# A change to a kernel

A Trainium2 kernel in Tile. Each change is traced through the code before it is run; then its result is given, and at the end why.

## The inputs

From the reference program:

~~~python
D_MODEL = 1024
BATCH = 1
SEQ = 256
DEPTH = 4
GRID_W = 64
CTX_LEN = 256
N_MIXERS = 3
N_ATTN_LAYERS = (DEPTH + 2) // N_MIXERS
N_RWKV_LAYERS = (DEPTH + 1) // N_MIXERS
N_POOL_LAYERS = DEPTH // N_MIXERS
N_MOD = 6
EPS = 1e-6
N_HEADS = 16
N_KV_HEADS = 4
HEAD_DIM = D_MODEL // N_HEADS
GQA_REP = N_HEADS // N_KV_HEADS
Q_WIDTH = N_HEADS * HEAD_DIM
KV_WIDTH = N_KV_HEADS * HEAD_DIM
QKV_WIDTH = Q_WIDTH + 2 * KV_WIDTH
ROPE_THETA = 10000.0
Q_BLOCK = 128
RWKV_HEAD = 64
RWKV_HEADS = D_MODEL // RWKV_HEAD
DECAY_LORA = 64
ICLR_LORA = 64
GATE_LORA = 160
GN_EPS = RWKV_HEAD * 1e-5
N_DIRS = 2
POOL_WINDOWS = (2, 4, 8, 16)
POOL_GROUP = D_MODEL // len(POOL_WINDOWS)
D_FF = 4 * D_MODEL
kernel_name = "hybrid_attn_rwkv7_pool_dit"
~~~

The reference program's inputs, by name, type and shape:

~~~text
x: float32 [1, 256, 1024]
c: float32 [1, 1024]
ctx: float32 [1, 256, 1024]
c_ctx: float32 [1024]
w_mod: float32 [4, 1024, 6144]
b_mod: float32 [4, 6144]
norm1_g: float32 [4, 1024]
norm2_g: float32 [4, 1024]
mlp_w_in: float32 [4, 1024, 4096]
mlp_w_out: float32 [4, 4096, 1024]
attn_w_qkv: float32 [2, 1024, 1536]
attn_q_gain: float32 [2, 64]
attn_k_gain: float32 [2, 64]
attn_w_o: float32 [2, 1024, 1024]
rwkv_mu: float32 [1, 6, 1024]
rwkv_w_rkv: float32 [1, 3, 1024, 1024]
rwkv_w0: float32 [1, 2, 1024]
rwkv_w1: float32 [1, 2, 1024, 64]
rwkv_w2: float32 [1, 2, 64, 1024]
rwkv_a0: float32 [1, 2, 1024]
rwkv_a1: float32 [1, 2, 1024, 64]
rwkv_a2: float32 [1, 2, 64, 1024]
rwkv_g1: float32 [1, 1024, 160]
rwkv_g2: float32 [1, 160, 1024]
rwkv_k_k: float32 [1, 1024]
rwkv_k_a: float32 [1, 1024]
rwkv_r_k: float32 [1, 1024]
rwkv_ln_g: float32 [1, 1024]
rwkv_ln_b: float32 [1, 1024]
rwkv_w_o: float32 [1, 1024, 1024]
pool_w: float32 [1, 4, 256, 256]
pool_scale: float32 [1, 1024]
~~~

## The kernel

This version passes the check below. Parts that the changes do not touch are left out, as marked.

~~~python
import numpy as np
import concourse.bass as bass
import concourse.tile as tile
from concourse import mybir
from contextlib import ExitStack, contextmanager
F32 = mybir.dt.float32
F32R = mybir.dt.float32r
AF = mybir.ActivationFunctionType
ALU = mybir.AluOpType
PSUM = bass.MemoryType.PSUM
D = 1024
T = 256
NT = 512
EPS = 1e-6
STREAMS = ((0, T), (T, NT))
TABLES = "natural_log_exp_and_others"
class Kern:
    def __init__(self, ctx, tc, d):
        self.ctx, self.tc, self.nc, self.d = ctx, tc, tc.nc, d
        nc = tc.nc
        P = lambda n, b, **k: ctx.enter_context(tc.tile_pool(name=n, bufs=b, **k))
        nc.scalar.preload_act_table_set(TABLES)
# ... lines 23 to 26 left out
        vp = self.const.tile([128, d["vecs"].shape[1]], F32, name="vecs_sb")
# ... lines 28 to 42 left out
        self.eps = self.const.tile([128, 1], F32, name="eps_sb")
        nc.vector.memset(self.eps, EPS)
        cc = self.v["c"]
        e = self.const.tile([128, 8, 2], F32, name="sil")
# ... lines 47 to 49 left out
        self.sc = self.const.tile([128, 8, 32], F32, name="sc_sb")
        nc.vector.memset(self.sc, 0.0)
        nc.vector.tensor_mul(self.sc[:, :, 0:2], cc, e)
        self.pick = self.const.tile([128, 2, 32], F32, name="pick")
# ... lines 54 to 56 left out
        self.pick4 = self.const.tile([128, 2], F32, name="pick4")
        nc.vector.tensor_reduce(self.pick4, self.c["ident"].rearrange("p (j s) -> p s j", j=4)[:, 0:2],
                                axis=mybir.AxisListType.X, op=ALU.add)
    def stream_tiles(self, dt):
        self.x = [self.const.tile([128, NT], dt, name=f"x{k}", tag=f"x{k}") for k in range(8)]
        self.ssum, self.sqr = [self.const.tile([128, NT], dt, name=n, tag=n) for n in ("ssum", "sqr")]
    def in_turn(self, insts):
        for p, q in zip(insts, insts[1:]):
            self.tc.add_manual_dep(q.ins, p.ins.name, mybir.DependencyInfo(mybir.DependencyClass.NoSync, mybir.DependencyReason.DATA),
                                   reason="in_turn")
    def ordered(self, on, steps):
        traced = self.nc.cur_bb.bb.instructions
        n = len(traced)
        steps()
        for i in list(traced[n:]) if on else ():
            if i.engine in IN_ORDER:
                if i.engine in self.last:
                    self.tc.add_manual_dep(i, self.last[i.engine].name, mybir.DependencyInfo(mybir.DependencyClass.NoSync,
                                           mybir.DependencyReason.DATA), reason="ordered")
                self.last[i.engine] = i
    def pool(self, name, bufs=1, **k):
        return self.tc.tile_pool(name=name, bufs=bufs, **k)
    def load_consts(self, pool, group):
        pack = pool.tile([128, self.d["c_" + group].shape[1]], F32, name="c_" + group)
        self.nc.sync.dma_start(pack, self.d["c_" + group])
        off = 0
        for name, w in CONSTS[group]:
            self.c[name] = pack[:, off:off + w]
            off += w
    @contextmanager
    def tables_after(self, inst):
        with self.tc.issue_after(inst.ins):
            load = self.nc.scalar.preload_act_table_set(TABLES)
        with self.tc.issue_after(load.ins):
            yield
    @contextmanager
    def weights(self, name, nraw):
        with ExitStack() as st:
            P = lambda n, b, **k: st.enter_context(self.pool(name + n, b, **k))
            self.wraw, self.tmp = P("_raw", nraw), P("_tmp", 2)
            self.psa, self.psq = P("_psa", 2, space=PSUM), P("_psq", 1, space=PSUM)
            yield
    @contextmanager
    def products(self, name, n, split, pieces=1):
        self.split, self.pieces, self.ring = split, pieces, []
        with self.pool(name, n, space=PSUM) as self.psm, self.pool(name + "_sp", split) as self.wsp:
            yield
    def mods_queue(self, layers):
        steps = [(i, g, k) for i in layers for g in range(3) for k in range(8)]
        self.todo, self.coming = steps[8:24], steps[24:]
        self.mods = {}
    def fill(self, n):
        for _ in range(min(n, len(self.todo))):
            self.mods_step(*self.todo.pop(0))
    def sums(self, n):
        for _ in range(min(n, len(self.coming))):
            self.mods_step(*self.coming.pop(0))
    def need(self, i, g):
        while self.todo and self.todo[0] <= (i, g, 7):
            self.fill(1)
        return self.mods[i]
    def park(self):
        for k in range(8):
            self.nc.sync.dma_start(self.d["x_keep"][:, k], self.x[k])
        self.stream_tiles(F32R)
    def unpark(self):
        self.stream_tiles(F32)
        for k in range(8):
            self.nc.sync.dma_start(self.x[k], self.d["x_keep"][:, k])
    def opening(self, c, A, p, out, rows):
        nc, m = self.nc, self.mods[0]["mod"]
        raw = self.wraw.tile([128, 8, 256], F32, name="wraw", tag="wraw")
# ... lines 129 to 142 left out
    def mods_step(self, i, g, k):
        nc = self.nc
        if (g, k) == (0, 0):
            m = self.modp.tile([128, 48, 2], F32, name="mod", tag="mod")
# ... lines 147 to 149 left out
        raw = self.wraw.tile([128, 2048], F32, name="wraw", tag="wraw")
        nc.sync.dma_start(raw, self.d["w_mod"][i, k * 128:(k + 1) * 128, g * 2048:(g + 1) * 2048])
        if i == 0:
            if k == 0:
                self.mps = self.psq.tile([128, 512], F32, name="mps", tag="mps")
# ... lines 155 to 157 left out
        else:
            if k == 0:
                self.acc = [self.accp.tile([128, 2048], F32, name=f"acc{s}", tag=f"acc{s}") for s in range(2)]
# ... lines 161 to 166 left out
            if k == 7:
                self.mps = self.psq.tile([128, 512], F32, name="mps", tag="mps")
# ... lines 169 to 174 left out
        mrow = self.tmp.tile([128, 512], F32, name="mrow", tag="mrow", bufs=1)
        pT = self.psq.tile([128, 4, 4, 32], F32, name="mpT", tag="mps")
# ... lines 177 to 187 left out
        A = r[f"A{n}"] = self.modp.tile([128, 8, 2], F32, name=f"A{n}", tag=f"A{n}")
# ... lines 189 to 191 left out
    def load(self, src):
        n = src.shape[1]
        raw = self.wraw.tile([128, 2, 8, 128], F32, name="wraw", tag="wraw")[:, :, :src.shape[2]]
        self.nc.sync.dma_start(raw[:, :n], src)
        return [raw[:, j] for j in range(n)]
    def split_tiles(self):
        if len(self.ring) < self.split:
            self.ring.append([self.wsp.tile([128, 8, 128], F32R, name="w" + z, tag="w" + z) for z in "HL"])
        else:
            self.ring.append(self.ring.pop(0))
        return self.ring[-1]
    def split_w(self, raw, tiles=None, pieces=None):
        nc, pieces = self.nc, pieces or self.pieces
        n = raw.shape[1]
        h, l = [z[:, :n] for z in tiles or self.split_tiles()]
        for a in range(0, n, n // pieces):
            sl = slice(a, a + n // pieces)
            nc.scalar.copy(h[:, sl], raw[:, sl])
            nc.vector.tensor_sub(l[:, sl], raw[:, sl], h[:, sl].bitcast(F32))
        return h, l
    def mm3(self, ps, w, xs, nk=8):
        wh, wl = w
        n = 0
        for k in range(nk):
            xh, xl = xs(k)
            for a, b in ((wh, xh), (wl, xh), (wh, xl)):
                self.nc.tensor.matmul(ps, lhsT=a[:, k], rhs=b, start=(n == 0), stop=(n == 3 * nk - 1))
                n += 1
    def mm3s(self, ws, xs, parts, nk=8):
        out = [self.psm.tile([128, NT], F32, name="mm", tag="mm")[:, :parts[-1][1]] for _ in ws]
        for lo, hi in parts:
            for k in range(nk):
                xh, xl = [x[:, lo:hi] for x in xs(k)]
                for ps, (wh, wl) in zip(out, ws):
                    for z, (a, b) in enumerate(((wh, xh), (wl, xh), (wh, xl))):
                        self.nc.tensor.matmul(ps[:, lo:hi], lhsT=a[:, k], rhs=b, start=(k == z == 0), stop=(k == nk - 1 and z == 2))
        return out
    def rsqrt(self, ps, r, t):
        nc = self.nc
        nc.scalar.activation(r, ps, AF.Ln, bias=self.eps[:, 0:1])
        nc.scalar.activation(r, r, AF.Exp, scale=-0.5)
        nc.vector.scalar_tensor_tensor(t, r, -0.5, r, op0=ALU.mult, op1=ALU.mult)
        nc.vector.scalar_tensor_tensor(t, ps, EPS, t, op0=ALU.add, op1=ALU.mult)
        nc.vector.scalar_tensor_tensor(r, t, 1.5, r, op0=ALU.add, op1=ALU.mult)
    def add_square(self, k, lo, hi):
        nc = self.nc
        sq = self.ssum if k == 0 else self.sqr
        nc.scalar.square(sq[:, lo:hi], self.x[k][:, lo:hi])
        if 0 < k < 7:
            nc.vector.tensor_add(self.ssum[:, lo:hi], self.ssum[:, lo:hi], sq[:, lo:hi])
    def first_squares(self):
        for k in range(8):
            sq = self.ssum if k == 0 else self.sqr if k == 7 else self.tmp.tile([128, NT], F32, name="sq", tag="sq")
            self.nc.scalar.square(sq, self.x[k])
            if 0 < k < 7:
                self.nc.vector.tensor_add(self.ssum, self.ssum, sq)
    @staticmethod
    def parts(lo, hi):
        return [(max(a, lo) - lo, min(b, hi) - lo) for a, b in STREAMS if a < hi and b > lo]
    def rstd(self, s):
        a, b = STREAMS[s]
        if s == 0:
            self.roots = [self.tmp.tile([128, NT], F32, name=z, tag=z) for z in ("rstd", "rst")]
        ps = self.psa.tile([128, NT], F32, name="ssp", tag="aux")[:, :b - a]
        for z, sq in enumerate((self.ssum, self.sqr)):
            self.nc.tensor.matmul(ps, lhsT=self.c["meanD"], rhs=sq[:, a:b], start=(z == 0), stop=(z == 1))
        self.rsqrt(ps, *[z[:, a:b] for z in self.roots])
    def norm_chunk(self, k, s, H, L, A, B, lo, a, b):
        nc = self.nc
        t = self.tmp.tile([128, T], F32, name="nt", tag="nt")[:, :b - a]
        nc.vector.scalar_tensor_tensor(t, self.x[k][:, a + lo:b + lo], A[:, k, s:s + 1], self.roots[0][:, a:b],
                                       op0=ALU.mult, op1=ALU.mult)
        last = nc.scalar.activation(H[:, a:b], t, AF.Identity, bias=B[:, k, s:s + 1])
        nc.vector.scalar_tensor_tensor(L[:, a:b], t, B[:, k, s:s + 1], H[:, a:b].bitcast(F32), op0=ALU.add, op1=ALU.subtract)
        return last
    def norm_tiles(self, pool, bufs=8):
        return [[pool.tile([128, NT], F32R, name="h" + z, tag="h" + z, bufs=bufs) for z in "HL"] for k in range(8)]
    def norm_split(self, A, B, lo, hi, pool, bufs=8):
        out = self.norm_tiles(pool, bufs)
        for s, (a, b) in enumerate(self.parts(lo, hi)):
            for k in range(8):
                self.norm_end = self.norm_chunk(k, s, *out[k], A, B, lo, a, b)
        return out
    def resid(self, ps, G, o, s, final=True):
        a, b = STREAMS[s]
        self.nc.vector.scalar_tensor_tensor(self.x[o][:, a:b], ps, G[:, o, s:s + 1], self.x[o][:, a:b],
                                            op0=ALU.mult, op1=ALU.add)
        if final:
            self.add_square(o, a, b)
    def project(self, src, xs, G, lo, hi, final=True, nk=8, then=None):
        for o2 in range(4):
            raws = self.load(src(o2))
            tiles = [None, None]
            for parts in ([[p] for p in self.parts(lo, hi)] if final and o2 == 3 else [self.parts(lo, hi)]):
                p, q = parts[0][0], parts[-1][1]
                for j, raw in enumerate(raws):
                    if tiles[j] is None:
                        tiles[j] = self.split_w(raw), self.psm.tile([128, NT], F32, name="mm", tag="mm")
# ... lines 290 to 297 left out
    def mlp(self, i, lo, hi):
        nc, d = self.nc, self.d
        n = hi - lo
        with self.products(f"pm{i}", 4, 3), self.pool(f"mlp{i}") as pool:
# ... lines 302 to 309 left out
            for fb in range(4):
                u = []
                for o2 in range(4):
# ... lines 313 to 315 left out
                    for raw in raws:
                        if first:
                            ps = first.pop(0)
                        else:
                            w = self.split_w(raw, pieces=2 if fb == 0 and o2 == 1 else None)
                            ps = self.psm.tile([128, NT], F32, name="mm", tag="mm")
                            self.mm3(ps[:, :n], w, hx)
                        r = pool.tile([128, NT], F32, name="relu", tag="relu", bufs=2)
                        nc.scalar.activation(r[:, :n], ps[:, :n], AF.Relu)
                        u2 = pool.tile([128, NT], F32, name="usq", tag="usq", bufs=2)
                        nc.gpsimd.tensor_mul(u2[:, :n], r[:, :n], r[:, :n])
                        uH = pool.tile([128, NT], F32R, name="uH", tag="uH", bufs=10)
                        uL = pool.tile([128, NT], F32R, name="uL", tag="uL", bufs=10)
# ... lines 329 to 334 left out
    def pool_layer(self, i, j):
        nc, d = self.nc, self.d
        with self.products(f"pp{i}", 2, 2), self.pool(f"pool{i}") as pool, self.pool(f"pz{i}", 2, space=PSUM) as psz:
            self.load_consts(pool, "pool")
            m = self.need(i, 0)
            raw = self.wraw.tile([128, 2, 8, 128], F32, name="wraw", tag="wraw")
# ... lines 341 to 343 left out
            gs = pool.tile([128, 8, 2], F32, name="pgs")
# ... lines 345 to 347 left out
            for g in range(4):
                if g % 2 == 0:
                    w = [z.rearrange("p (g k a) c -> p g k (a c)", g=2, k=2) for z in self.split_w(raw[:, g // 2])]
                outs = [self.psm.tile([128, NT], F32, name="mm", tag="mm") for _ in range(2)]
                for s, (a, b) in enumerate(STREAMS):
                    ps = psz.tile([128, 2, 256], F32, name="z", tag="z")
# ... lines 354 to 361 left out
                    z = pool.tile([128, 2, 256], F32, name="z", tag="z", bufs=4)
# ... lines 363 to 370 left out
    def first_products(self, j, h):
        nc, d = self.nc, self.d
        A = self.modp.tile([128, 8, 2], F32, name="A0", tag="A0")
        m = self.modp.tile([128, 48, 2], F32, name="mod", tag="mod")
        self.mods[0] = dict(mod=m, B0=m[:, 0:8], G0=m[:, 16:24], B1=m[:, 24:32], G1=m[:, 40:48], A0=A)
        share = [self.psq.tile([128, 2, 256], F32, name="mps", tag="mps"), self.psa.tile([128, 8, 2, 2], F32, name="mpT", tag="aux"),
                 self.tmp.tile([128, 2, 256], F32, name="mrow", tag="mrow", bufs=1)]
# ... lines 378 to 380 left out
        pv = [self.psm.tile([128, 2, 256], F32, name="mm", tag="mm") for _ in range(2)]
        pk = [self.psm.tile([128, NT], F32, name="mm", tag="mm") for _ in range(2)]
        def op_d(k):
            next(steps[k])
        def op_w(n):
            if n == 1:
                raws[n] = self.wraw.tile([128, 8, 256], F32, name="wraw", tag="wraw")
                nc.sync.dma_start(raws[n], d["w_v"][j])
            else:
                raws[n] = self.load(d["w_qk"][j, (4, 0, 0)[n]])
        def op_s(n):
            w[n] = self.split_v(raws[n], parts[:2]) if n else [self.split_w(*z) for z in zip(raws[n], parts[2:])]
        def op_n(k):
            for s, (a, b) in enumerate(STREAMS):
                self.norm_chunk(k, s, *h[k], A, m[:, 0:8], 0, a, b)
        def op_k(k):
            hh, hl = h[k]
            for p, (wh, wl) in zip(pk, w[0]):
                for z, (x, y) in enumerate(((wh, hh), (wl, hh), (wh, hl))):
                    nc.tensor.matmul(p, lhsT=x[:, k], rhs=y, start=(k == z == 0), stop=(k == 7 and z == 2))
        def op_v(k):
            wh, wl = [x(k) for x in w[1]]
            for t in range(4):
                xh, xl = [x[:, t * 128:(t + 1) * 128] for x in h[k]]
                for z, (x, y) in enumerate(((xh, wh), (xl, wh), (xh, wl))):
                    nc.tensor.matmul(pv[t // 2][:, t % 2], lhsT=x, rhs=y, start=(k == z == t % 2 == 0), stop=(k == 7 and z == 2),
                                     skip_group_check=True)
# ... lines 408 to 411 left out
    def split_v(self, raw, tiles=(None, None), pieces=None):
        ws = [self.split_w(raw[:, 4 * z:4 * z + 4].rearrange("p k (a c) -> p (k a) c", c=128), tiles[z], pieces) for z in range(2)]
        return [lambda k, y=y: ws[k // 4][y][:, 2 * (k % 4):2 * (k % 4) + 2].rearrange("p a c -> p (a c)") for y in range(2)]
    def attn_layer(self, i, j, last):
        nc, d = self.nc, self.d
        nq = T if last else NT
        with ExitStack() as st:
# ... lines 419 to 421 left out
            gain = pool.tile([128, 2], F32, name="qkgain")
            nc.vector.tensor_scalar_mul(gain[:, 0:1], self.v["qk_gain"][:, j, 0:1], 0.125)
            nc.vector.tensor_copy(gain[:, 1:2], self.v["qk_gain"][:, j, 1:2])
            kS = [pool.tile([128, 2, 2, NT], F32R, name=f"k{z}") for z in "HL"]
            vn = pool.tile([128, 4, 256], F32, name="vn")
            def headnorm(ps, n, g, dst):
                sq = self.tmp.tile([128, NT], F32, name="sq", tag="sq")
                nc.scalar.square(sq[:, :n], ps[:, :n])
                p2 = self.psa.tile([128, NT], F32, name="hn", tag="aux")
                nc.tensor.matmul(p2[:, :n], lhsT=self.c["meanH"], rhs=sq[:, :n], start=True, stop=True)
                nc.vector.tensor_scalar_mul(dst[:, :n], ps[:, :n], gain[:, g:g + 1])
                pr = self.psa.tile([128, NT], F32, name="rot", tag="aux")
                nc.tensor.matmul(pr[:, :T], lhsT=self.c["rot"], rhs=dst[:, :T], start=True, stop=True)
                r, t = [self.tmp.tile([128, NT], F32, name=z, tag=z)[:, :n] for z in ("rstd", "rst")]
                self.rsqrt(p2[:, :n], r, t)
                t2 = pool.tile([128, T], F32, name="qr", tag="qr", bufs=1)
# ... lines 438 to 441 left out
            def halves(src, hf, n, H, L, both):
                x, y = [slice(64 * z, 64 * z + 64) for z in (hf, 1 - hf)]
                nc.scalar.copy(H[x, :n], src[x, :n])
                if both:
                    nc.scalar.copy(H[y, :n], src[x, :n])
                    nc.vector.tensor_sub(L[x, :n], src[x, :n], H[x, :n].bitcast(F32))
                nc.vector.tensor_sub(L[y, :n], src[x, :n], H[x, :n].bitcast(F32))
            def k_head(jj, ps):
                t = pool.tile([128, NT], F32, name="qT", tag="qT", bufs=2)
                headnorm(ps, NT, 1, t)
                for hf in range(2):
                    halves(t, hf, NT, kS[0][:, jj, hf], kS[1][:, jj, hf], True)
            def q_head(ps):
                t = pool.tile([128, NT], F32, name="qT", tag="qT", bufs=2)
                headnorm(ps, nq, 0, t)
                q = pool.tile([128, 2, nq], F32R, name="qS", tag="qS", bufs=6)
                for hf in range(2):
                    halves(t, hf, nq, q[:, hf], q[:, hf], False)
                self.fill(FILL["attn"][1])
                return q
            def q_product(raw):
                w = self.split_w(raw)
                ps = self.psm.tile([128, NT], F32, name="mm", tag="mm")
                self.mm3(ps[:, :nq], w, lambda k: (h[k][0][:, :nq], h[k][1][:, :nq]))
                return ps
# ... lines 467 to 488 left out
            if i:
# ... lines 490 to 494 left out
                raw = self.wraw.tile([128, 8, 256], F32, name="wraw", tag="wraw")
                nc.sync.dma_start(raw, d["w_v"][j])
                vw = self.split_v(raw, pieces=2)
                for t in range(4):
                    ps = self.psm.tile([128, NT], F32, name="mm", tag="mm")
# ... lines 500 to 507 left out
            for P in range(2):
# ... lines 509 to 512 left out
                oP = [[pool.tile([128, NT], F32R, name=f"h{z}", tag=f"h{z}", bufs=12) for z in "HL"] for r in range(4)]
                o += oP
                for qt in range(nq // 128):
                    self.fill(FILL["attn"][2])
                    k0, nk = (0, 4) if qt < 2 else (2, 2)
                    po = psx.tile([128, NT], F32, name="po", tag="po", bufs=1)
                    pts = []
                    for hf in range(2):
                        PT = hp.tile([128, 4, 4, 128], F32, name="PT", tag="PT", bufs=2)
                        for r in range(4):
                            ps = psx.tile([128, NT], F32, name="sc", tag="sc")
# ... lines 524 to 526 left out
                            mx = hp.tile([128, 1], F32, name="mx", tag="mx", bufs=4)
                            nc.vector.reduce_max(mx, ps[:, :nk * 128], axis=mybir.AxisListType.X, negate=True)
                            sm = hp.tile([128, 1], F32, name="sm", tag="sm", bufs=4)
                            p = hp.tile([128, NT], F32, name="p", tag="p", bufs=3)
# ... lines 531 to 533 left out
                            pt = self.psa.tile([128, 4, 128], F32, name="pt", tag="aux")
# ... lines 535 to 551 left out
    def rwkv_layer(self, i):
        nc, d, v = self.nc, self.d, self.v
        with self.pool("rwR", side="right") as R:
            with self.products("pr", 4, 2, 2), self.pool("rwM") as M:
                k, vv, r, hid, xr = self.rwkv_project(R, M, i)
            self.scope.close()
            G = self.need(i, 1)["G0"]
            with self.pool("rwW", side="right") as W, self.pool("ps_w", 1, space=PSUM, side="right") as psw:
                with self.pool("rwU") as U, self.pool("ps_u", 1, space=PSUM) as psu:
                    y = self.rwkv_scan(R, W, U, psw, psu, k, vv, r, hid, xr)
                self.scope.enter_context(self.weights("wb", 3))
                self.rwkv_output(R, W, psw, y, G)
    def rwkv_output(self, R, W, ps, y, G):
        nc, d = self.nc, self.d
        n = EARLY
        bank = lambda: ps.tile([128, NT], F32, name="pre", tag="pre", bufs=2)
        def early(o, w, parts):
            p = bank()
            lo, hi = STREAMS[parts[0]][0], STREAMS[parts[-1]][1]
            self.mm3(p[:, lo:hi], w, lambda kk: [x[:, lo:hi] for x in y[kk]], n)
            for st in parts:
                a, b = STREAMS[st]
                self.resid(p[:, a:b], G, o, st, False)
        def last(st):
            a, b = STREAMS[st]
            for o in range(8):
                p = bank()[:, a:b]
                self.mm3(p, end[o], lambda kk: [x[:, a:b] for x in y[7]], 1)
                self.resid(p, G, o, st)
            self.rstd(st)
        end, kept = [], []
        for o in range(8):
            raw = [W.tile([128, 4, 128], F32, name=n, tag=n) for n in (("tw", "cum"), ("iL", "E"))[o % 2]]
            w = [W.tile([128, 8, 128], F32R, name=n, tag=n, bufs=b) for n, b in (("KB", 2), ("AR", 3))]
# ... lines 586 to 594 left out
            if o == 0:
                for z, tag in enumerate(("key", "ta")):
                    t = W.tile([128, NT], F32, name=tag, tag=tag)
                    nc.sync.dma_start(t, d["w_ro_end"][:, z * NT:z * NT + NT])
                    H, L = [R.tile([128, NT], F32R, name="kvr", tag="kvr", bufs=24) for _ in range(2)]
# ... lines 600 to 606 left out
    def rwkv_project(self, R, M, i):
# ... lines 608 to 613 left out
        A, B = m["A0"], m["B0"]
        muk = M.tile([128, 2, 8], F32, name="muk")
        nc.vector.tensor_scalar_mul(muk[:, 0], v["mu"][:, 2], 0.5)
        nc.vector.tensor_scalar(muk[:, 1], v["mu"][:, 2], -1.0, 1.0, op0=ALU.mult, op1=ALU.add)
        hs = [M.tile([128, NT], F32, name="h", tag="h", bufs=8) for _ in range(8)]
        def normed(k, s):
            a, b = STREAMS[s]
            t = self.tmp.tile([128, T], F32, name="nt", tag="nt")
            nc.vector.scalar_tensor_tensor(t, self.x[k][:, a:b], A[:, k, s:s + 1], rs[:, a:b], op0=ALU.mult, op1=ALU.mult)
            nc.scalar.activation(hs[k][:, a:b], t, AF.Identity, bias=B[:, k, s:s + 1])
        def first_mix():
            out = [[M.tile([128, NT], F32R, name="h" + z, tag="h" + z, bufs=n) for z, n in (("H", 9), ("L", 8))] for _ in range(8)]
            for k in range(8):
                h.append(hs[k])
                xx.append(M.tile([128, NT], F32, name="xx", tag="xx", bufs=8))
            def one(k, s):
# ... lines 630 to 638 left out
                t = self.tmp.tile([128, T], F32, name="mk", tag="sq")
                nc.scalar.mul(t, hk[:, a:b], muk[:, 1, k:k + 1])
                nc.vector.scalar_tensor_tensor(t, sk[:, a:b], muk[:, 0, k:k + 1], t, op0=ALU.mult, op1=ALU.add)
                H, L = [z[:, a:b] for z in out[k]]
# ... lines 643 to 649 left out
        def centre():
            for k in range(8):
                nc.vector.scalar_tensor_tensor(xx[k], xx[k], 0.5, h[k], op0=ALU.mult, op1=ALU.subtract)
        def mix(mi, spare=False, dst=None):
            out = []
            for k in range(8):
                t = self.tmp.tile([128, NT], F32, name="rst", tag="rst")
                nc.vector.scalar_tensor_tensor(t, xx[k], v["mu"][:, mi, k:k + 1], h[k], op0=ALU.mult, op1=ALU.add)
                if dst:
                    H, L = dst[k]
                elif spare:
                    H, L = [R.tile([128, NT], F32R, name="kvr", tag="kvr", bufs=24) for _ in range(2)]
                else:
                    H = M.tile([128, NT], F32R, name="hH", tag="hH", bufs=9)
                    L = M.tile([128, NT], F32R, name="hL", tag="hL", bufs=8)
# ... lines 665 to 668 left out
        def proj(raw, xs):
            w = self.split_w(raw)
            ps = self.psm.tile([128, NT], F32, name="mm", tag="mm")
            self.mm3(ps, w, xs)
            return ps
        ss = self.psa.tile([128, NT], F32, name="kss", tag="aux")
        res = {}
        hid = {}
        def full(name, z, xs, then=None, blocks=4):
            res[name] = []
            squares = []
            def head_sums():
                for o, sq in squares:
                    nc.tensor.matmul(ss[32:64], lhsT=self.c["sel"][:, o * 32:o * 32 + 32], rhs=sq, start=(o == 0), stop=(o == 7))
                squares.clear()
            for o2 in range(blocks):
                raws = ahead if (z, o2) == (1, 0) else self.load(d["w_rkv"][z, o2])
                first = self.mm3s([self.split_w(raw) for raw in raws], xs, STREAMS if z == 1 else [(0, NT)]) if o2 == 0 else None
                for jj, raw in enumerate(raws):
# ... lines 688 to 691 left out
                    t = R.tile([128, NT], F32, name="kvr", tag="kvr", bufs=24)
                    nc.scalar.copy(t, ps)
                    if name == "k":
                        sq = self.tmp.tile([128, NT], F32, name="sq", tag="sq")
# ... lines 696 to 705 left out
        hid["w"] = R.tile([128, NT], F32, name="hid_w")
# ... lines 707 to 710 left out
        hid["a"] = R.tile([128, NT], F32, name="hid_a")
        nc.scalar.copy(hid["a"], ps)
        pg = self.mm3s([self.split_w(raw) for raw in self.load(d["w_l1"][1])], xg, [(0, NT)])
        hid["g"] = R.tile([128, 2, NT], F32, name="hid_g")
# ... lines 715 to 718 left out
        def inverse_norm():
            hid["kinv"] = kinv = hid["g"][32:64, 1]
            km = self.tmp.tile([128, NT], F32, name="rst", tag="rst")[32:64]
            kt = self.tmp.tile([128, NT], F32, name="rst", tag="rst")[32:64]
            nc.vector.tensor_scalar_max(km, ss[32:64], 1e-24)
            nc.scalar.activation(kinv, km, AF.Sqrt)
            nc.vector.reciprocal(kinv, kinv)
            nc.vector.scalar_tensor_tensor(kt, kinv, -0.5, kinv, op0=ALU.mult, op1=ALU.mult)
            nc.vector.tensor_mul(kt, kt, km)
            nc.vector.scalar_tensor_tensor(kinv, kt, 1.5, kinv, op0=ALU.add, op1=ALU.mult)
        full("v", 2, mix(3), inverse_norm)
        rest = [R.tile([128, NT], F32R, name="kvr", tag="kvr", bufs=24) for _ in range(6)]
# ... lines 731 to 733 left out
    def rwkv_scan(self, R, W, U, ps, psu, K, V, Rr, hid, xr):
        nc, d, v, c = self.nc, self.d, self.v, self.c
        self.load_consts(W, "rwkvB")
        DEC = float(np.exp(-0.5))
        GN = 64 * 1e-5
        geps = W.tile([128, 1], F32, name="gneps")
        nc.vector.memset(geps, GN)
        hb = W.tile([128, 4, 8], F32, name="halfb")
        nc.vector.tensor_scalar_mul(hb[:, 0:2], v["w0"], 0.5)
        nc.vector.tensor_scalar_mul(hb[:, 2:4], v["a0"], 0.5)
        ka = W.tile([128, 2, 8], F32, name="kaff")
# ... lines 745 to 748 left out
        Tm = [U.tile([128, 2, 4, 64], F32, name=f"Tm{z}") for z in range(2)]
# ... lines 750 to 755 left out
        NB = 3
        self.it = 0
        shared = [U.tile([128, NT], F32R, name=n, tag=n, bufs=2) for n in ("P", "P", "Rp", "Rp", "Q", "Q")]
# ... lines 759 to 763 left out
        def block(o):
            raw = [W.tile([128, 4, 128], F32, name=n, tag=n, bufs=2) for n in ("yc", "yvar")]
            w = [U.tile([128, 8, 128], F32R, name=n, tag=n, bufs=2) for n in ("XR", "VU")]
            for z in range(2):
                nc.sync.dma_start(raw[z], d["w_rkv"][0, o // 2][:, o % 2, 4 * z:4 * z + 4])
            for z in range(2):
                nc.scalar.copy(w[0][:, 4 * z:4 * z + 4], raw[z])
            for z in range(2):
                nc.vector.tensor_sub(w[1][:, 4 * z:4 * z + 4], raw[z], w[0][:, 4 * z:4 * z + 4].bitcast(F32))
            blocks[o] = w, psu.tile([128, NT], F32, name="rps", tag=("chain", "yps")[o % 2], bufs=1)
        def later(n):
            for _ in range(min(n, len(queue))):
# ... lines 776 to 782 left out
                if kk == 7:
                    t = R.tile([128, NT], F32, name="kvr", tag="kvr", bufs=24)
                    nc.scalar.copy(t, p)
                    Rr.append(t)
        def place(z):
            at = lambda plan: plan[min(self.it + 4, len(plan) - 1)].get(z, 0)
            later(at(LATER))
        with self.pool("rwDram", 1, space=bass.MemoryType.DRAM) as dr:
            Ls = [dr.tile([128, 520], F32, name=f"Ls{z}") for z in range(NB)]
            Xs = [dr.tile([2, 128, 520], F32, name=f"Xs{z}") for z in range(NB)]
            def full(ap, gg):
                f = ap.rearrange("a b -> (a b)").rearrange("(n r) -> n r", r=4160)[8 * gg:8 * gg + 8, 0:4096]
                return f.rearrange("u (s t) -> s u t", t=64)
            def diag(ap):
                f = ap.rearrange("a b -> (a b)").rearrange("(n r) -> n r", r=1040)[:, 0:1024]
                return f.rearrange("n (s t) -> n s t", t=64)[:, :, 0:16]
            def clear():
                zero = Tm[1].rearrange("p h q t -> p (h q t)")
                for z in range(NB):
                    for y in range(2):
                        nc.sync.dma_start(Xs[z][y][:, 0:512], zero)
                        nc.sync.dma_start(Xs[z][y][:, 512:520], zero[:, 0:8])
            flat = lambda ap: ap.rearrange("p a t -> p (a t)")
            def pt(z=1):
                return ps.tile([128, NT], F32, name="pre", tag=("lora", "pre")[z], bufs=2)
            def front_a(cc, s, w2, st):
# ... lines 809 to 812 left out
                kkn = W.tile([128, T], F32, name="kkn")
                nc.vector.scalar_tensor_tensor(kkn, kc[:, sl], v["k_k"][:, cc:cc + 1], pk[:, :T], op0=ALU.mult, op1=ALU.mult)
                yield
                tw = W.tile([128, 2, T], F32, name="tw")
                ta = W.tile([128, 2, T], F32, name="ta")
# ... lines 818 to 826 left out
                cum = W.tile([128, 2, T], F32, name="cum")
# ... lines 828 to 831 left out
                E = W.tile([128, 2, 4, 65], F32, name="E")
# ... lines 833 to 835 left out
                lam = W.tile([128, 2, 4], F32, name="lam", tag="lam", bufs=4)
                nc.gpsimd.tensor_copy(lam, E[:, :, :, 64])
                iL = W.tile([128, 2, T], F32, name="iL")
                nc.scalar.activation(iL, cum, AF.Exp, scale=-1.0)
                key = W.tile([128, 2, T], F32, name="key")
                nc.scalar.activation(key, ta, AF.Identity, scale=ka[:, 0, cc:cc + 1], bias=ka[:, 1, cc:cc + 1])
                nc.gpsimd.tensor_mul(key, key, kc[:, sl].unsqueeze(1).broadcast_to([128, 2, T]))
                kkh = W.tile([128, T], F32, name="kkh", tag="t1")
# ... lines 844 to 847 left out
            def front_b(cc, s, st, it):
                E, iL = st["E"], st["iL"]
                AR = W.tile([128, 4, 2, 2, 64], F32, name="AR", tag="AR", bufs=3)
                KB = W.tile([128, 2, 4, 2, 64], F32, name="KB", tag="KB", bufs=2)
# ... lines 852 to 855 left out
                    nc.vector.tensor_mul(AR[:, :, 0, g(dd)], tv(st["kkn"]), E[:, dd, :, 0:64])
                    nc.gpsimd.tensor_mul(AR[:, :, 1, g(dd)], tv(Rr[cc][:, s * T:s * T + T]), E[:, dd, :, 1:65])
                yield
                NG = U.tile([128, 2, 2, 4, 3, 64], F32, name="NG", tag="NG", bufs=2)
# ... lines 860 to 870 left out
                st.update(AR=AR, KB=KB, NG=NG, N=U.tile([64, 272], F32, name="Nb", tag="Nb", bufs=1))
                nc.sync.dma_start(sq16(st["N"]), diag(Ls[it % NB]))
            def front_c(cc, s, st):
# ... lines 874 to 877 left out
                ks = W.tile([128, T], F32, name="ks")
# ... lines 879 to 881 left out
                XR = U.tile([128, 2, 4, 2, 64], F32, name="XR", tag="XR", bufs=2)
                VU = U.tile([128, 2, 4, 2, 64], F32, name="VU", tag="VU", bufs=2)
                vr = W.tile([128, T], F32, name="vr", tag="t1")
# ... lines 885 to 912 left out
            def base(st, it):
                N, X = st["N"], Xs[it % NB]
                ZZ = U.tile([64, 2, 272], F32, name="Zb", tag="Zb", bufs=1)
# ... lines 916 to 918 left out
                tm = U.tile([64, 8, 8, 8], F32, name="tb")
                wt = U.tile([64, 8, 8], F32, name="tc")
# ... lines 921 to 940 left out
                XX = [U.tile([128, 2, 4, 64], F32, name="XT", tag="XT", bufs=2),
                      U.tile([128, 2, 4, 64], F32, name="X", tag="X", bufs=2)]
# ... lines 943 to 948 left out
            def bank():
                return psu.tile([128, 2, 4, 64], F32, name="inv", tag="inv", bufs=2)
            def mv(st):
                NG, VU, XR = [st[n] for n in ("NG", "VU", "XR")]
                p = bank()
                for dd, hh, q in units:
                    nc.tensor.matmul(p[rows(g(dd)), hh, q], lhsT=NG[rows(dd), dd, hh, q, 0], rhs=VU[rows(dd), dd, q, hh],
                                     start=True, stop=True)
                place("k")
                nc.scalar.copy(XR[:, :, :, 1], p)
                yield
            def levels(st):
                NG, XT, X = [st[n] for n in ("NG", "XT", "X")]
                L = lambda rw, dd, hh, q: NG[rw, dd, hh, q, 0]
                of = lambda t: (lambda rw, dd, hh, q: t[rw, hh, q])
                def prod(lhs, rhs):
                    p = bank()
                    for dd, hh, q in units:
                        u = (rows(g(dd)), dd, hh, q)
                        nc.tensor.matmul(p[u[0], hh, q], lhsT=lhs(*u), rhs=rhs(*u), start=True, stop=True)
                    return p
                for lv, m in enumerate((16, 32)):
                    def cols(t, z):
                        if m == 16:
                            return t.rearrange("p h q (k z m) -> p (h q) k z m", z=2, m=m)[:, :, :, z]
                        return t.rearrange("p h q (z m) -> p (h q) z m", z=2)[:, :, z]
# ... lines 975 to 990 left out
            def chunks(st):
                AR, NG, XR, VU, XT = [st[n] for n in ("AR", "NG", "XR", "VU", "XT")]
                G1 = U.tile([128, 2, 4, 64], F32, name="G1")
                for hh in range(2):
                    p = psu.tile([128, 4, 2, 64], F32, name="inv", tag="inv", bufs=2)
# ... lines 996 to 1004 left out
                P = U.tile([128, 2, 4, 64], F32, name="P", tag="P", bufs=2)
                Rp = U.tile([128, 2, 4, 64], F32, name="Rp", tag="Rp", bufs=2)
                pd = [psu.tile([128, 4, 2, 64], F32, name="inv", tag="inv", bufs=2) for _ in range(2)]
# ... lines 1008 to 1016 left out
                yp = psu.tile([128, 2, T], F32, name="yps", tag="yps", bufs=1)
# ... lines 1018 to 1025 left out
                p = psu.tile([128, 2, 4, 64], F32, name="inv", tag="inv", bufs=2)
                Q = U.tile([128, 2, 4, 64], F32, name="Q", tag="Q", bufs=2)
# ... lines 1028 to 1034 left out
            def chain(st, s):
                nonlocal S
                P, Rp, Q, yp, lam = [st[n] for n in ("P", "Rp", "Q", "yp", "lam")]
                for q in range(4):
                    if s == 1 and q == 0:
                        S = U.tile([128, 2, 64], F32, name="S", tag="S", bufs=3)
# ... lines 1041 to 1045 left out
                    if not (s == 0 and q == 3):
                        bank = psu.tile([128, NT], F32, name="chain", tag="chain", bufs=1)
# ... lines 1048 to 1053 left out
                        S = U.tile([128, 2, 64], F32, name="S", tag="S", bufs=3)
# ... lines 1055 to 1064 left out
            def finish_a(cc, s, yp, y2):
                sl = slice(s * T, s * T + T)
                y = W.tile([128, T], F32, name="yf", tag="t1")
# ... lines 1068 to 1076 left out
                last[0] = nc.scalar.copy(y2[1][:, sl], yp[:, 1])
            def inverse_std(var, r):
                nc.scalar.activation(r, var, AF.Ln, bias=geps[:, 0:1])
                nc.scalar.activation(r, r, AF.Exp, scale=-0.5)
            def finish_b(two):
                for step in range(5):
                    for cc, r in two:
                        y, var = ycs[cc]
                        if step == 0:
                            nc.vector.scalar_tensor_tensor(var, var, GN, r, op0=ALU.add, op1=ALU.mult)
                        if step == 1:
                            nc.vector.scalar_tensor_tensor(var, var, -0.5, r, op0=ALU.mult, op1=ALU.mult)
                        if step == 2:
                            nc.vector.scalar_tensor_tensor(r, var, 1.5, r, op0=ALU.add, op1=ALU.mult)
                        if step == 3:
                            nc.vector.tensor_mul(y, y, r)
                        if step == 4:
                            nc.scalar.activation(y, y, AF.Identity, scale=v["ln_g"][:, cc:cc + 1], bias=v["ln_b"][:, cc:cc + 1])
                            nc.gpsimd.tensor_add(y, y, V[cc])
                    if step < 3:
                        yield
            def gate(cc, w2, y, r):
                pf = pt(0)
                nc.tensor.matmul(pf, lhsT=w2[:, 0], rhs=hid["g"][:, 0], start=True, stop=False)
                nc.tensor.matmul(pf, lhsT=w2[0:32, 1], rhs=hid["g"][0:32, 1], start=False, stop=True)
                nc.scalar.copy(r, pf)
                nc.vector.tensor_mul(y, y, r)
                H, L = [R.tile([128, NT], F32R, name="kvr", tag="kvr", bufs=24) for _ in range(2)]
                nc.scalar.copy(H, y)
                nc.vector.tensor_sub(L, y, H.bitcast(F32))
                out.append((H, L))
            out, ycs, last = [], [], [None]
            order = [(cc, s) for cc in range(8) for s in (1, 0)]
            S = None
            w2s = {}
            fl = lambda t: t.rearrange("p d q z t -> p (d q z t)")
            sts = {}
            def stage(op, n):
                cc, s = order[n]
                st = sts[n] = sts.get(n, {})
                if op == "a":
                    if s == 1:
                        w2s[cc] = [W.tile([128, 3, 128], F32, name="wl", tag="wl", bufs=2)]
                        nc.sync.dma_start(w2s[cc][0], d["w_l2"][cc][:, 0:3])
                    return front_a(cc, s, w2s[cc][0], st)
                if op == "b":
                    if n == 0:
                        clear()
                    return front_b(cc, s, st, n)
                if op == "z":
                    return base(st, n)
                if op == "c":
                    return front_c(cc, s, st)
                if op == "k":
                    return mv(st)
                if op == "l":
                    return levels(st)
                if op == "h":
                    if s == 1:
                        w2s[cc].append(W.tile([128, 2, 128], F32, name="wg", tag="wg", bufs=3))
                        nc.sync.dma_start(w2s[cc][1], d["w_l2"][cc][:, 3:5])
                    return chunks(st)
                if op == "x":
                    return chain(st, s)
                if op == "f":
                    if s == 1:
                        ycs.append([W.tile([128, NT], F32, name=n, tag=n, bufs=2) for n in ("yc", "yvar")])
                    return finish_a(cc, s, st["yp"], ycs[cc])
                return norms(cc, s)
            def norms(cc, s):
                two = []
                if s == 0 and (cc % 2 or cc >= SINGLE):
                    two = list(zip((cc - 1, cc) if cc < SINGLE else (cc,), (self.ssum, self.sqr)))
                    with self.tables_after(last[0]):
                        for c2, r in two:
                            inverse_std(ycs[c2][1], r)
                    yield
                    yield from finish_b(two)
                for c2, r in two:
                    yield
                    gate(c2, w2s[c2][1], ycs[c2][0], r)
                yield
            self.last = {}
            live = {}
            for n in range(-4, len(order)):
                self.it = n
                if n == LEND:
                    later(len(queue))
                    self.unpark()
                for op, ahead in STEPS[n >= 0]:
                    unit = op.lower(), n + ahead
                    if not 0 <= unit[1] < len(order):
                        continue
                    if unit not in live:
                        live[unit] = stage(*unit)
                    self.ordered(n >= ORDERED, lambda: next(live[unit], None))
            for _ in live["g", len(order) - 1]:
                pass
            traced = len(nc.cur_bb.bb.instructions)
            assert all(next(z, live) is live for z in live.values()) and traced == len(nc.cur_bb.bb.instructions)
            return out
CONSTS = {
    "base": [("ident", 128), ("meanD", 128), ("meanH", 128)],
    "attn": [("rot", 128), ("cos", 256), ("sin", 256)],
    "pool": [("window", 2048)],
    "rwkvA": [("sel", 256)],
    "rwkvB": [("center", 128), ("gmask", 128), ("lmask", 32), ("odd32", 1), ("eye64", 64),
              ("scanm", 256)],
}
OPENING = "d0 w0 d1 m0 m1 s0 n0 n1 w1 d2 m2 s1 d3 n2 k0 v0 m3 n3 k1 k2 d4 d5 v1 m4 k3 d6 d7 n4 v2 m5 m6 k4 n5 k5 n6 m7 w2 n7 v3 v4 k6 k7 v5 v6 v7"
FIRST_HEADS = "k1 k0 p0 p1 q0 q1 v0"
FILL = dict(mlp=[0, 0] + 24 * [1] + 6 * [0], attn=(1, 1, 2))
AHEAD = dict(l=1, k=1, x=0, z=2, c=2, f=0, h=1, b=3, a=4, g=0, G=-1, A=3)
STEPS = [[(z, AHEAD[z]) for z in order.split()] for order in (
    "k l l l l z z z z z c c c c c c h h h h h A A b b b b a a",
    "G x c c x x c x x l x c l z k x G l A c A l x f c z z G h h b f a z G h z h h b G G f b b a g")]
ORDERED = 0
IN_ORDER = (mybir.EngineType.PE, mybir.EngineType.DVE)
LATER = [dict(a=2, b=2, c=2, d=2, k=4, l=4, m=4, h=4, i=4, x=4)] * 5 + [{}]
LATER_SPLIT = 3
LEND = -2
EARLY, SINGLE = 7, 6
BOTH = 6
VECS = [("c", (8, 2)), ("b_mod", (4, 48)), ("norm_g", (4, 16)), ("pool_scale", (8,)), ("qk_gain", (2, 2)),
        ("mu", (6, 8)), ("w0", (2, 8)), ("a0", (2, 8)), ("k_k", (8,)), ("k_a", (8,)), ("r_k", (8,)), ("ln_g", (8,)),
        ("ln_b", (8,))]
HEADS = [4 * (2 * P + hf) + r for P in range(2) for r in range(4) for hf in range(2)]
def consts():
    f = np.float32
    c = {}
    eye = np.eye(128, dtype=f)
    c["ident"] = eye
    c["meanD"] = np.full((128, 128), 1.0 / D, f)
    t = np.arange(T)
    win = np.zeros((T, 4, T), f)
    for g, w in enumerate((2, 4, 8, 16)):
        lo, hi = np.clip(t - w // 2, 0, T), np.clip(t + w // 2, 0, T)
        inside = (t[:, None] >= lo) & (t[:, None] < hi)
        win[:, g] = inside * (f(1) / (hi - lo).astype(f)) - np.eye(T, dtype=f)
    c["window"] = win.reshape(2, 128, 4 * T).transpose(1, 0, 2).reshape(128, 8 * T)
    c["meanH"] = np.kron(np.eye(2, dtype=f), np.ones((64, 64), f)) / 64
    c["center"] = eye - c["meanH"]
    rot = np.zeros((128, 128), f)
    for p in range(128):
        if p % 64 < 32:
            rot[p + 32, p] = -1.0
        else:
            rot[p - 32, p] = 1.0
    c["rot"] = rot
    nf = 16
    inv = (f(10000.0) ** (-np.arange(nf, dtype=f) / f(nf))).astype(f)
    ar = (t // 64).astype(f)[:, None] * inv
    ac = (t % 64).astype(f)[:, None] * inv
    ang = np.concatenate([ar, ac], 1).astype(f).T
    ang = np.tile(ang, (4, 1)).astype(np.float64)
    c["cos"] = np.cos(ang).astype(f)
    c["sin"] = np.sin(ang).astype(f)
    sel = np.zeros((128, 8, 32), f)
    for o in range(8):
        for hf in range(2):
            sel[hf * 64:hf * 64 + 64, o, 2 * o + hf] = 1
    c["sel"] = sel.reshape(128, 256)
    a, b = np.meshgrid(np.arange(64), np.arange(64), indexing="ij")
    c["gmask"] = np.tile(np.concatenate([a < b, a <= b], 1).astype(f), (2, 1))
    k, z = a // 16, b[:, :32] // 16
    c["lmask"] = np.tile(k[:, :32] == 2 * z + 1, (2, 1)).astype(f)
    c["odd32"] = np.tile(a[:, :1] // 32, (2, 1)).astype(f)
    c["eye64"] = np.tile(np.eye(64, dtype=f), (2, 1))
    sm = np.ones((128, 4, 64), f)
    sm[:, :, 0] = 0
    c["scanm"] = sm.reshape(128, 256)
    return {"c_" + g: np.ascontiguousarray(np.concatenate([c[n] for n, _ in L], 1)) for g, L in CONSTS.items()}
def chan(a):
    a = np.asarray(a)
    a = a.reshape(a.shape[:-1] + (a.shape[-1] // 128, 128))
    return np.moveaxis(a, -1, 0)
def pieces(w):
    K, N = w.shape
    return np.ascontiguousarray(w.reshape(K // 128, 128, N // 256, 2, 128).transpose(2, 1, 3, 0, 4))
def layout(inp):
    inp = {k: np.asarray(v) for k, v in inp.items()}
    d = {}
    xx = np.concatenate([inp["x"][0], inp["ctx"][0]], 0)
    d["xT"] = np.ascontiguousarray(xx.T.reshape(8, 128, NT).transpose(1, 0, 2))
    d["w_mod"] = inp["w_mod"]
    wm = inp["w_mod"][0, :, :2048].reshape(8, 128, 2, 8, 128)
    d["w_mod0"] = np.ascontiguousarray(wm.transpose(3, 1, 0, 2, 4)).reshape(8, 128, 8, 256)
    d["w_in"] = np.stack([pieces(inp["mlp_w_in"][i]) for i in range(4)])
    wo = inp["mlp_w_out"]
    d["w_out"] = np.stack([np.concatenate([pieces(wo[i, f * 1024:(f + 1) * 1024]) for f in range(4)]) for i in range(4)])
    d["pool_w"] = np.ascontiguousarray(inp["pool_w"][0].reshape(2, 4, 128, 2, 128).transpose(2, 0, 1, 3, 4)).reshape(128, 2, 8, 128)
    hp = np.concatenate([np.arange(h * 64, h * 64 + 64) for h in HEADS])
    wq = inp["attn_w_qkv"]
    d["w_qk"] = np.stack([pieces(np.concatenate([w[:, hp], w[:, 1024:1280]], 1)) for w in wq])
    d["w_v"] = np.stack([np.ascontiguousarray(w[:, 1280:].reshape(8, 128, 256).transpose(1, 0, 2)) for w in wq])
    d["w_ao"] = np.stack([pieces(w[hp]) for w in inp["attn_w_o"]])
    v = {}
    qk = np.stack([inp["attn_q_gain"], inp["attn_k_gain"]], -1)
    v["qk_gain"] = np.tile(qk.transpose(1, 0, 2), (2, 1, 1))
    v["c"] = np.stack([chan(inp["c"][0]), chan(inp["c_ctx"])], -1)
    v["b_mod"] = chan(inp["b_mod"])
    v["norm_g"] = np.concatenate([chan(inp["norm1_g"]), chan(inp["norm2_g"])], -1)
    R = lambda n: inp["rwkv_" + n][0]
    v["mu"] = chan(R("mu"))
    v["w0"], v["a0"] = chan(R("w0")), chan(R("a0"))
    for n in ("k_k", "k_a", "r_k", "ln_g", "ln_b"):
        v[n] = chan(R(n))
    d["w_rkv"] = np.stack([pieces(R("w_rkv")[z]) for z in range(3)])
    d["w_ro"] = pieces(R("w_o"))
    d["w_ro_end"] = np.ascontiguousarray(R("w_o")[896:])
    lora = lambda w: w.transpose(1, 0, 2).reshape(D, 128)
    d["w_l1"] = pieces(np.concatenate([lora(R("w1")), lora(R("a1")), R("g1"), np.zeros((D, 96), np.float32)], 1))
    g2 = R("g2")
    l2 = np.stack([R("w2").reshape(128, D), R("a2").reshape(128, D), g2[:128],
                   np.concatenate([g2[128:], np.zeros((96, D), np.float32)], 0)])
    selT = np.zeros((1, 128, D), np.float32)
    for n in range(16):
        selT[0, 32 + n, n * 64:n * 64 + 64] = 1
    l2 = np.concatenate([l2[:2], selT, l2[2:]])
    d["w_l2"] = np.ascontiguousarray(l2.reshape(5, 128, 8, 128).transpose(2, 1, 0, 3))
    v["pool_scale"] = chan(inp["pool_scale"][0])
    d["vecs"] = np.ascontiguousarray(np.concatenate([v[n].reshape(128, -1) for n, _ in VECS], 1))
    d.update(consts())
    return d
def build(tc, d, layers=(0, 1, 2, 3)):
    with ExitStack() as ctx:
        K = Kern(ctx, tc, d)
        nc = tc.nc
        K.mods_queue(layers)
        d["x_keep"] = ctx.enter_context(K.pool("keep", space=bass.MemoryType.DRAM)).tile([128, 8, NT], F32, name="x_keep")
        with ExitStack() as K.scope:
# ... lines 1308 to 1322 left out
def kernel(**inputs):
# ... lines 1324 to 1327 left out
    d = {n: nc.dram_tensor("in_" + n, a.shape, mybir.dt.from_np(a.dtype), kind="ExternalInput").ap()
         for n, a in arrays.items()}
    d["out"] = nc.dram_tensor("out_x", (128, 8, T), F32, kind="ExternalOutput").ap()
# ... lines 1331 to 1336 left out
~~~

## The check

Each version is built for the chip and then run in the instruction-level simulator with its race detector on. The run must end, and the outputs must be finite and agree with the reference within bounds. A version can fail by a data race, a semaphore race, a deadlock, NaN or inf, wrong values, a read of memory that it has not written, or a refusal by the build. The simulator fills memory that was never written with NaN and refuses most reads of bytes that still belong to an earlier tile. Tile gives a tile its slot at its first write; tiles of one tag take their slots in the order in which the code first writes them, while other ready work may be reordered; a deadlock over slots is found when the kernel is built.

## Change 1, to the kernel above

~~~diff
--- before.py
+++ after.py
@@ -1189,7 +1189,7 @@
 AHEAD = dict(l=1, k=1, x=0, z=2, c=2, f=0, h=1, b=3, a=4, g=0, G=-1, A=3)
 STEPS = [[(z, AHEAD[z]) for z in order.split()] for order in (
     "k l l l l z z z z z c c c c c c h h h h h A A b b b b a a",
-    "G x c c x x c x x l x c l z k x G l A c A l x f c z z G h h b f a z G h z h h b G G f b b a g")]
+    "G x c c x x c x x c l x k l z z x G l A c A l x f c z z G h h f a G h b h z h b G G f b b a g")]
 ORDERED = 0
 IN_ORDER = (mybir.EngineType.PE, mybir.EngineType.DVE)
 LATER = [dict(a=2, b=2, c=2, d=2, k=4, l=4, m=4, h=4, i=4, x=4)] * 5 + [{}]
~~~

### Trace

1. The diff has one hunk, the steady string of `STEPS`.
   - c4 moves ahead of l1.
   - `k` moves from after l2/z1 to between l1 and l2.
   - z2 moves up beside z1; the remaining z steps shift.
   - The tail `h h b f a z G h z h h b` becomes `h h f a G h b h z h b`, so the first `b` now follows the first `a`.
   - Buffers touched through the generators include PSUM tag `inv` (2 slots), U tiles XR, VU, NG, XT, X, Nb, and W tiles kkn, AR, KB, E, iL. Shapes and operands stay.

2. Does every generator still run to its end? Old counts: G6 x8 c6 l4 z5 k1 A2 f3 h5 b4 a2 g1, 47 steps. New counts, in the same order: 6, 8, 6, 4, 5, 1, 2, 3, 5, 4, 2, 1, also 47. The closing assert on exhausted generators is therefore not upset by a lost step.

3. Does `k` between l1 and l2 take an `inv` bank that is still needed? `mv` of unit n+1 takes one bank and copies it into XR before its yield. `levels` takes banks through `prod`; what it does around its yields is left out. At most one bank held over a yield plus that of `mv` fits two slots. XR and VU of unit n+1 come from `front_c` one iteration earlier (`c=2` against `k=1`). No fault follows from the printed lines.

4. Does c4 or the earlier z2 lose an input? c and z both work on unit n+2, whose b ran at the previous iteration (`b=3`). Units within one operation keep their own order. `Nb` of unit n+3 is created in front_b after the NG part, hence after b1; z5 precedes b2 in the new string, so base(n+2) ends before that slot is wanted. The insides of base and front_c are left out.

5. Do the h steps still release NG in time? NG has 2 slots; NG(n+3) is created after front_b's first yield, so at b2. h5, the last read of NG(n+1) in chunks, precedes b2. This closes. AR (3 slots) at b1 needs AR(n) free; h of unit n finished one iteration before.

6. Does a1 before b1 matter? At iteration n, `a` is unit n+4 and `b` is unit n+3. front_a has `kkn = W.tile([128, T], F32, name="kkn")`, then `nc.vector.scalar_tensor_tensor(kkn, ...)`, then `yield`. W is `self.pool("rwW", side="right")`, whose default is `bufs=1`; no override appears on kkn. So there is one kkn slot. front_b, before its first `yield`, has `nc.vector.tensor_mul(AR[:, :, 0, g(dd)], tv(st["kkn"]), E[:, dd, :, 0:64])`, the reader of unit n+3's kkn.

7. First steady trip, n=0. The preamble ends `A A b b b b a a`, so at n=-1 the `a a` steps start unit 3 and write kkn(3). At n=0, A1 and A2 finish unit 3. In the old string b1 (unit 3) reads kkn(3), then a1 (unit 4) writes kkn(4) into the freed slot. In the new string a1 comes first: kkn(4) needs the slot of kkn(3), while b1's read of kkn(3) is traced later, after G4 and h3.

8. Could the scheduler hoist b1's read above a1's write? `ordered(n >= ORDERED, ...)` is on at n=0, with `ORDERED = 0`. IN_ORDER contains DVE, and both instructions are `nc.vector`. Each traced DVE instruction gets an edge on the preceding one, so b1's multiply must follow a1's kkn write. The write waits for kkn(3) to be released; that release waits for all accessors of kkn(3), the b1 multiply among them. The cycle is closed.

9. Could an omitted line break the cycle? Lines 809 to 812 must supply `sl`, `kc` and `pk` with its product before kkn, which leaves little room for an earlier yield. If one were there, the kkn write would fall at a2, after b4, and the cycle would vanish. The store into `st` is also left out, though its reader names it `kkn`. A middle trip such as n=5 repeats the conflict with units 9 and 8; at n=12 and after, unit n+4 lies outside the 16 and a1 is skipped.

10. The count, bank and NG suspicions closed. The single-slot kkn conflict arises at the first steady trip and holds on every schedule, because the forced DVE order opposes the slot release. The forecast is a slot deadlock found while the kernel is built.

Verdict before the run: it deadlocks (chance of passing: 5 in 100).

### Result

The version deadlocked.

~~~text
DeadlockException: Deadlock detected!
Tile wg_9504 (needed by I-9505, InstDMACopy from kernel.py::1137) is waiting for a slot of tag 'wg' (without tag= or offset=, a tile's tag is its name) of pool 'rwW' (bufs=3); all of that tag's slots are held by wg_7153, wg_7925, wg_8697.
Tile E_7869 (needed by I-7870, InstMemset from kernel.py::833) is waiting for a slot of tag 'E' (without tag= or offset=, a tile's tag is its name) of pool 'rwW' (bufs=1); all of that tag's slots are held by E_7481.
Tile Zb_7834 (needed by I-7837, InstMemset from kernel.py::921) is waiting for a slot of tag 'Zb' (without tag= or offset=, a tile's tag is its name) of pool 'rwU' (bufs=1); all of that tag's slots are held by Zb_7438.
Tile wl_9123 (needed by I-9124, InstDMACopy from kernel.py::1120) is waiting for a slot of tag 'wl' (without tag= or offset=, a tile's tag is its name) of pool 'rwW' (bufs=2); all of that tag's slots are held by wl_7568, wl_8340.
Tile vr_7711 (needed by I-7712, InstTensorCopy from kernel.py::885) is waiting for a slot of tag 't1' of pool 'rwW' (bufs=1); all of that tag's slots are held by yf_7524.
Tile kkn_7572 (needed by I-7573, InstTensorScalarPtr from kernel.py::814) is waiting for a slot of tag 'kkn' (without tag= or offset=, a tile's tag is its name) of pool 'rwW' (bufs=1); all of that tag's slots are held by kkn_7298.
Tile inv_7636 (needed by I-7638, InstMatmult from kernel.py::1031) is waiting for a slot of tag 'inv' (without tag= or offset=, a tile's tag is its name) of pool 'ps_u' (bufs=2); all of that tag's slots are held by inv_7576, inv_7577.
If the tiles on a line above must be live at the same time, raise bufs= for their tag or give some of them another tag.
  line 1331, in kernel: with tile.TileContext(nc) as tc:
~~~

## Trying a fix

Steps 6 to 8 found it: `kkn_7572`, needed by I-7573 at line 814, waits for the one `kkn` slot, held by `kkn_7298`. The repair must run the first `b` before the first `a`; a second slot would instead cost space in `rwW`.

~~~diff
--- before.py
+++ after.py
@@ -1190,5 +1190,5 @@
 STEPS = [[(z, AHEAD[z]) for z in order.split()] for order in (
     "k l l l l z z z z z c c c c c c h h h h h A A b b b b a a",
-    "G x c c x x c x x c l x k l z z x G l A c A l x f c z z G h h f a G h b h z h b G G f b b a g")]
+    "G x c c x x c x x c l x k l z z x G l A c A l x f c z z G h h f b a G h h z h b G G f b b a g")]
 ORDERED = 0
 IN_ORDER = (mybir.EngineType.PE, mybir.EngineType.DVE)
~~~

The multiply that reads the old `kkn` now precedes the next `kkn` write, so DVE order and slot release agree. All counts stay, and `h`, `f`, `G` and `a` keep the order among themselves of the passing string. The earlier c4, `k` and z2 moves remain; all of them precede the reported cycle in the first trip. Left-out bodies of `base` and `levels` could still hide a PSUM conflict in later trips, but none shows. Chance of passing: 88 in 100.

The patched version passed the check.

The run confirms that reading the old `kkn` before the next write clears the deadlock; the patched version was not run on a chip. The patch cures the fault and keeps the earlier `c`, `k` and `z` moves, giving up only the place of the first `b` behind `a`. A second `kkn` slot might keep that too, if space allows; no run tested it. The forecast's hidden PSUM conflict was a guess at left-out bodies; none appeared.

## Why change 1 failed

Tile frees a slot only after every accessor of the old tile is done, while `ordered` makes each DVE instruction follow the one traced before it. With one slot, the old tile's DVE read therefore has to be traced before the next tile's DVE write. The unchanged string satisfied this with `h h b f a`, where the first `b` stands ahead of `a`.

On a chip. The build stops while the instructions are being ordered, so no program exists and nothing reaches a chip.

The trace in hindsight. Steps 6 to 8 decided it and hold: the single slot, the order of the traced read and write, and the DVE chain that stops the read from moving up. The recount of 47 steps, the unit offsets and the n=12 limit agree with the code.

Steps 3, 4 and 5 rested on left-out parts of `levels`, `base`, `front_c` and `chunks`. The patched version keeps the earlier c4, `k` and z2, so those moves do not deadlock there. It leaves z5 where change 1 put it, between h4 and h5, and places only the first `b` differently, so it does not test the failing tail as written. Step 9's doubt about an earlier yield in left-out lines is settled by the message, which shows the `kkn` write itself waiting for the slot.

To carry over. When the interleaving of generators is reordered under a forced per-engine order, check for each tag of one slot, as here, that a tile's last use on that engine is traced before that engine's first use of the next tile in the tag.
